# A change to a kernel

A Trainium2 kernel in raw Bass. Each change is traced through the code before it is run; then its result is given, and at the end why.

## The inputs

From the reference program:

~~~python
D_MODEL = 1024
BATCH = 1
SEQ = 256
DEPTH = 1
N_META = 16
NORM_EPS = 1e-6
DA_HEADS = 8
DA_HEAD_DIM = 64
DA_V_DIM = 2 * DA_HEAD_DIM
DA_QK = DA_HEADS * 2 * DA_HEAD_DIM
DA_V = DA_HEADS * DA_V_DIM
Q_BLOCK = 128
ALIBI_SLOPES = tuple(2.0 ** (-8.0 * (h + 1) / DA_HEADS) for h in range(DA_HEADS))
DN_HEADS = 8
DN_HEAD_DIM = 128
DN_QK = DN_HEADS * DN_HEAD_DIM
DN_V = DN_HEADS * DN_HEAD_DIM
DN_CONV = 4
DN_CHUNK = 64
N_GROUPS = 4
EXPERTS_PER_GROUP = 8
N_EXPERTS = N_GROUPS * EXPERTS_PER_GROUP
D_EXPERT = 256
TOP_K = 2
IN_SIZES = (DA_QK, DA_QK, DA_V, DN_QK, DN_QK, DN_V, DN_V, DN_HEADS, DN_HEADS, D_MODEL, D_MODEL)
IN_OFFSETS = tuple(int(s) for s in np.cumsum(IN_SIZES)[:-1])
W_IN_COLS = int(sum(IN_SIZES))
kernel_name = "hybrid_diffattn_gdn_hmoe_block"
F32 = jnp.float32
~~~

The reference program's inputs, by name, type and shape:

~~~text
x: float32 [1, 256, 1024]
meta_tokens: float32 [16, 1024]
norm1_w: float32 [1, 1024]
w_in: float32 [1, 1024, 9232]
lambda_q1: float32 [1, 64]
lambda_k1: float32 [1, 64]
lambda_q2: float32 [1, 64]
lambda_k2: float32 [1, 64]
da_subln_w: float32 [1, 128]
dn_conv_w: float32 [1, 4, 3072]
dn_A_log: float32 [1, 8]
dn_dt_bias: float32 [1, 8]
dn_norm_w: float32 [1, 128]
w_branch_attn: float32 [1, 1024, 1024]
w_branch_dn: float32 [1, 1024, 1024]
w_out: float32 [1, 1024, 1024]
norm2_w: float32 [1, 1024]
router_group_w: float32 [1, 1024, 4]
router_group_b: float32 [1, 4]
router_expert_w: float32 [1, 1024, 32]
router_expert_b: float32 [1, 32]
expert_w_gate: float32 [1, 32, 1024, 256]
expert_w_up: float32 [1, 32, 1024, 256]
expert_w_down: float32 [1, 32, 256, 1024]
final_norm_w: float32 [1024]
~~~

## The kernel

This version passes the check below. Parts that the changes do not touch are left out, as marked.

~~~python
from contextlib import ExitStack
import math
import concourse.bass as bass
from concourse import mybir
P = 128
D = 1024
NC = D // P
Q = P // 2
META = 16
SEQ = 256
L = META + SEQ
TT = SEQ // P
H = 8
SCALE = 64 ** -0.5
LAMBDA_INIT = 0.8 - 0.6 * math.exp(-0.3 * 0)
EPS = 1e-6
NEG = -1e30
CONV = 4
N_GROUPS, PER_GROUP, N_EXPERTS, D_EXPERT = 4, 8, 32, 256
EPB = 4
N_BATCH = N_EXPERTS // EPB
CAP = P // EPB
UNIT = 2048
SLOTS = 12
TWINS = (0, 1, 2, 3, 4, 5, 6, 8, 9, 10, 11)
NSS = 3 * H
F32 = mybir.dt.float32
F32R = mybir.dt.float32r
I32 = mybir.dt.int32
ALU = mybir.AluOpType
ACT = mybir.ActivationFunctionType
AX = mybir.AxisListType.X
W_COL = dict(aq=0, ak=1024, av=2048, dq=3072, dk=4096, dv=5120, gate=6144, ga=7184, gb=8208)
BA_COL = 7168
KINDS = ["ak", "av", "aq", "dq", "dk", "dv", "gate", "ga", "ya", "gb", "yd", "out"]
TILES = [(kind, j) for kind in KINDS for j in range(8)]
FIRST = {kind: 8 * i for i, kind in enumerate(KINDS)}
# ... lines 38 to 49 stand in the diff
N_UNITS = len(TILES) // 2
V_NORM1, V_SUBLN, V_DNW, V_NORM2, V_CONV = 0, 8, 9, 10, 18
N_VEC = V_CONV + CONV * 3 * H
def hybrid_block(nc, x, meta_tokens, norm1_w, w_in, lambda_q1, lambda_k1, lambda_q2, lambda_k2, da_subln_w,
                 dn_conv_w, dn_A_log, dn_dt_bias, dn_norm_w, w_branch_attn, w_branch_dn, w_out, norm2_w,
                 router_group_w, router_group_b, router_expert_w, router_expert_b, expert_w_gate,
                 expert_w_up, expert_w_down, final_norm_w, out, dbg=None):
    with ExitStack() as ctx:
        def sem(name):
            return ctx.enter_context(nc.semaphore(name))
        FLOATS = 53100
        base = -(-nc.sbuf_base // 64) * 64
        arena = nc.alloc_sbuf_tensor_at("arena", [P, FLOATS], F32, offset=base)
        bank = [ctx.enter_context(nc.psum_tensor(f"bank{i}", [P, 512], F32)) for i in range(8)]
        top = [0]
        def at(start, *shape):
            n = math.prod(shape)
            ap = arena[:, start:start + n]
            if len(shape) == 2:
                return ap.rearrange("p (a b) -> p a b", b=shape[1])
            if len(shape) == 3:
                return ap.rearrange("p (a b c) -> p a b c", b=shape[1], c=shape[2])
            return ap
        def rounded(name, start, a, b, kind=F32R):
            t = nc.alloc_sbuf_tensor_at(name, [P, a * b], kind, offset=base + 4 * start)
            return t[:, :].rearrange("p (a b) -> p a b", b=b)
        def new(*shape):
            start = top[0]
            top[0] += math.prod(shape)
            assert top[0] <= FLOATS, top[0]
            return at(start, *shape)
        ring = new(SLOTS, UNIT)
        w_hi = [rounded(f"w_hi{i}", TSLOTS * UNIT + i * D if i < NSPLIT else FREE * UNIT, NC, P) for i in range(NSPLIT + 1)]
        ring_lo = [rounded(f"ring_lo{i}", i * UNIT, NC, 2 * P) for i in range(TSLOTS)]
        ya_hi = rounded("ya_hi", YA_SLOT * UNIT, H, SEQ)
        out_hi = [rounded(f"out_hi{i}", OUT_HI[i] * UNIT, NC, 2 * P) for i in range(4)]
        out_lo = [ring_lo[(N_UNITS - 4 + i) % TSLOTS] for i in range(4)]
        spare = (YA_SLOT + 1) * UNIT
        gx, gs = at(spare, 2, SEQ), at(spare + 2 * SEQ, 2, SEQ)
        S = at(spare + 4 * SEQ, H, P)
# ... lines 90 to 141 left out
        q_sq = at(OUT_HI[1] * UNIT, H, SEQ)
# ... lines 143 to 213 left out
        tile_ready, tile_copied, mixed = sem("tile_ready"), sem("tile_copied"), sem("mixed")
# ... lines 215 to 222 left out
        out_hi_ready, out_lo_ready = sem("out_hi_ready"), sem("out_lo_ready")
# ... lines 224 to 242 left out
        branch_v = {k: w[0].rearrange("(c p) n -> p c n", p=P)
                    for k, w in (("ya", w_branch_attn), ("yd", w_branch_dn), ("out", w_out))}
# ... lines 245 to 250 left out
        def unit(u):
            return ring[:, u % TSLOTS, :].rearrange("p (c n) -> p c n", c=NC)
# ... lines 253 to 255 left out
        def split_source(eng, q):
            u, half = divmod(SPLIT[q], 2)
            eng.wait_ge(slot_in[u % TSLOTS], 16 * (u // TSLOTS + 1))
            return unit(u)[:, :, half * P:(half + 1) * P]
        def low_of(n):
            u, half = divmod(n, 2)
            return ring_lo[u % TSLOTS][:, :, half * P:(half + 1) * P]
        def split_high(q):
            src = split_source(nc.scalar, q)
            before = [p for p in range(q) if HI_OF[p] == HI_OF[q]]
            if before:
                nc.scalar.wait_ge(tile_ready, SPLIT[before[-1]] + 1)
            nc.scalar.activation(w_hi[HI_OF[q]], src, ACT.Copy).then_inc(w_hi_ready, 1)
        def split_low(q):
            src = split_source(nc.vector, q)
            nc.vector.wait_ge(w_hi_ready, q + 1)
            nc.vector.tensor_tensor(low_of(SPLIT[q]), src, w_hi[HI_OF[q]].bitcast(F32), ALU.subtract).then_inc(w_lo_ready, 1)
        def splits_at(n):
            if n not in SPLIT:
                return []
            return [q for q in SPLITS_AT[SPLIT.index(n)] if q < len(SPLIT)]
        def row(v, n):
            return v.rearrange("a n -> (a n)").unsqueeze(0).broadcast_to([P, n])
        def gate_up_in(s, odd):
            return gate_up_twin[s] if odd and s in TWINS else ring[:, s, :]
        def gate_up(s, odd):
            return gate_up_in(s, odd).rearrange("p (c f) -> p c f", c=NC)
        def down_in(e, odd):
            return down_twin[e] if odd and NC + e in TWINS else ring[:, NC + e, :]
        def down_of(e, odd):
            return down_in(e, odd).rearrange("p (c n) -> p c n", c=2)
        ARRIVAL = (2, 0, 1)
        TOKENS = [slice(META + t * P, META + (t + 1) * P) for t in range(TT)] + [slice(0, META)]
        BY_DVE = ("ya", "yd", "out")
        def wait_tile_out(eng, n):
            kind = TILES[n][0]
            same = [i for i in range(n + 1) if (TILES[i][0] in BY_DVE) == (kind in BY_DVE)]
            eng.wait_ge(mixed if kind in BY_DVE else tile_copied, len(same))
        ATT_UNITS = H * TT
# ... lines 295 to 304 stand in the diff
        def spread_bank(h):
            return bank[5 + h % 2]
        def merge_rows(a, width):
            return a.unsqueeze(2).broadcast_to([P, a.shape[1], width])
        TR = []
# ... lines 310 to 317 stand in the diff
        STEPS = ["s0", "s1", "s2", "s3", "s4", "s5", "s6", "s7", "t1", "x2", "t2", "x3", "t3", "v", "o", "q"]
        META_STEPS = ["s0", "s1", "s2", "s3", "s4", "s5", "s6", "s7", "w", "m"]
        GROUPS = [[("meta", 0, s)] for s in META_STEPS]
        for s in STEPS[:-1]:
            GROUPS.append([(0, 0, s), (0, 1, s)])
        GROUPS += [[(1, 0, "s0"), (1, 1, "s0")], [(0, 0, "q"), (0, 1, "q")]]
        for s in STEPS[1:]:
            GROUPS.append([(1, 0, s), (1, 1, s)])
        DN = [k for group in GROUPS for k in group]
        SIGNALS = {
            "dve": {"s0": ("masked", "a0"), "s1": ("a",), "s2": ("a16",), "s3": ("a2", "p"), "s4": ("a4",), "s5": ("a8",), "s6": ("t16",),
                    "s7": ("kd", "bv"), "t1": ("t32",), "x2": ("r",), "t2": ("t64",), "x3": ("x3",), "t3": ("t128",), "w": ("um",),
                    "m": ("m",), "o": ("state", "sumsq"), "q": ("normed",)},
            "act": {"s0": ("decay", "grow"), "s2": ("at",), "s3": ("a2",), "s4": ("a4",), "s5": ("a8",), "s7": ("x1", "tt"),
                    "x2": ("x2",), "v": ("v",), "m": ("m",), "o": ("sq", "kept"), "q": ("root",)},
            "pool": {"s2": ("q_scaled",), "s5": ("off",), "q": ("gated",)},
        }
        NOT_META, NOT_CHUNK, NOT_LAST = ("p", "grow", "x1", "q_scaled", "off"), ("bv",), ("kd", "state")
        def signals(engine, t, step):
            if engine == "pe":
                return [step]
            skip = NOT_META if t == "meta" else NOT_CHUNK + (NOT_LAST if t == TT - 1 else ())
            return [name for name in SIGNALS[engine].get(step, ()) if name not in skip]
        def count_of(engine, t, c, name):
            made = [(chunk, name_) for chunk, chain, step in DN if chain == c for name_ in signals(engine, chunk, step)]
            return made.index((t, name)) + 1
        def wait_dn(eng, engine, t, c, name):
            eng.wait_ge({"pe": dn_pe, "dve": dn_dve, "act": dn_act, "pool": dn_pool}[engine][c], count_of(engine, t, c, name))
        def small(c, i, half):
            return work[c][i].rearrange("p h (a e) -> p a (h e)", a=1)[:, 0, half * 4 * Q:(half + 1) * 4 * Q].rearrange("p (h e) -> p h e", e=Q)
        def diagonal(a, q):
            return a[q * Q:(q + 1) * Q, :, q * Q:(q + 1) * Q]
# ... lines 350 to 353 left out
        filler = list(range(FIRST["dq"] + SLOTS_A, FIRST["yd"] - AFTER))
        after = list(range(FIRST["yd"] - AFTER, FIRST["yd"]))
# ... lines 356 to 358 left out
        for i, group in enumerate(GROUPS):
            MIX_ORDER += [("dn", k) for k in group]
            if 2 <= i < H + 2:
                MIX_ORDER.append(("spread", i - 2))
# ... lines 363 to 369 left out
        for what in MIX_ORDER:
            if what[0] == "half":
                n, half = what[1]
                if half == 0:
                    BEHIND.append(("split", n))
                else:
                    held.append(("tile", n))
            elif what[0] == "spread":
                BEHIND.append(what)
            else:
                BEHIND += held
                BEHIND.append(what)
                held = []
                if len(META_STEPS) < steps_seen <= len(META_STEPS) + 4:
                    BEHIND.append(("ya_split", steps_seen - len(META_STEPS) - 1))
                if steps_seen == 0:
                    BEHIND.append(("roots", None))
                steps_seen += 1
        BEHIND += held
        for i, n in enumerate(after):
            MIX_ORDER.append(("tile", n))
            BEHIND += [("split", n)] + ([("result", i)] if i < 2 else []) + [("tile", n)]
        block = ctx.enter_context(nc.Block())
        @block.sync
        def _(sp):
            sp.dma_start(xin[0:META, 2, :], meta_tokens).then_inc(x_in[2], 16)
            def load_unit(first_expert, odd, s):
                signal = (twin_in if odd and s in TWINS else slot_in)[s]
                if s < NC:
                    e, m = divmod(s, 2)
                    src, dst = (w_gate_e, w_up_e)[m], gate_up_in(s, odd)
                else:
                    e = s - NC
                    src, dst = w_down_r, down_in(e, odd)
                sp.dma_start(dst, src[:, bass.ds(first_expert + e, 1), :].rearrange("p a x -> p (a x)")).then_inc(signal, 16)
            for t in range(TT):
                sp.dma_start(xin[:, t, :], x[0, t * P:(t + 1) * P, :]).then_inc(x_in[t], 16)
            for u in range(N_UNITS):
                kind, j = TILES[2 * u]
                if u >= TSLOTS:
                    sp.wait_ge(tile_ready, 2 * (u - TSLOTS) + 2)
                src = branch_v[kind] if kind in branch_v else w_in_v
                c0 = (0 if kind in branch_v else W_COL[kind]) + j * P
                sp.dma_start(unit(u), src[:, :, c0:c0 + 2 * P]).then_inc(slot_in[u % TSLOTS], 16)
                if u == TSLOTS - 1:
                    for i, v in enumerate((lambda_q1, lambda_k1, lambda_q2, lambda_k2)):
                        sp.dma_start(lam_in[:, i, :], row(v, 64)).then_inc(small_in, 16)
# ... lines 417 to 423 stand in the diff
                if u == N_UNITS - 3:
                    sp.wait_ge(tile_ready, FIRST["gb"] + 8)
                    for twin in (4, 5):
                        load_unit(EPB, True, twin)
                    for t in range(TT):
                        sp.dma_start(h_tok[:, t, :], x[0, t * P:(t + 1) * P, :]).then_inc(h_in, 16)
            load_unit(EPB, True, NC)
            sp.wait_ge(yd_lo_ready, 2)
            load_unit(EPB, True, NC - 2)
            sp.wait_ge(gate_ready, 3 * H)
            load_unit(0, False, SLOTS - 1)
            def wait_tiles(s):
                if s < TSLOTS:
                    sp.wait_ge(tile_ready, 2 * (N_UNITS - TSLOTS + s) + 2)
                else:
                    sp.wait_ge(tile_ready, FIRST["out"] + 2 * OUT_HI.index(s) + 2)
            out_slots = [u % TSLOTS for u in range(FIRST["out"] // 2, N_UNITS)]
            for s in range(TSLOTS):
                if s not in out_slots:
                    wait_tiles(s)
                    load_unit(0, False, s)
            sp.wait_ge(mixed, 2 * NC)
            for s in (0, 1):
                load_unit(EPB, True, s)
            for i, s in enumerate(out_slots):
                wait_tiles(s)
                load_unit(0, False, s)
                wait_tiles(OUT_HI[i])
                load_unit(0, False, OUT_HI[i])
            sp.wait_ge(tile_ready, len(TILES))
            for s in (2, 3, NC + 2):
                load_unit(EPB, True, s)
# ... lines 456 to 504 left out
        def _(pool):
# ... lines 506 to 610 left out
            pool.wait_ge(tile_ready, FIRST["gb"] + 8)
# ... lines 612 to 622 left out
        def _(pe):
# ... lines 624 to 628 left out
            for i, t in enumerate(ARRIVAL):
# ... lines 630 to 647 left out
            def tile(n, chunks=range(NC)):
                kind, j = TILES[n]
                u, half = divmod(n, 2)
                if n in SPLIT:
                    q = SPLIT.index(n)
                    hi, lo = w_hi[HI_OF[q]], low_of(n)
                if chunks[0] == 0:
                    if n in SPLIT:
                        wait_split(pe, q)
                    else:
                        pe.wait_ge(slot_in[u % TSLOTS], 16 * (u // TSLOTS + 1))
# ... lines 659 to 661 left out
                if kind == "out":
                    t, i = j % 2, j // 2
                    pe.wait_ge(out_lo_ready, i + 1)
                    for c in chunks:
                        if j == 0:
                            pe.wait_ge(mix_lo_ready, c + 1)
                        for k, (a, b) in enumerate(((mix_hi, out_hi), (mix_hi, out_lo), (mix_lo, out_hi))):
                            last = pe.matmul(ps[:, 0:SEQ], a[:, c, t * P:(t + 1) * P], b[i][:, c, :],
                                             start=(c == 0 and k == 0), stop=(c == NC - 1 and k == 2))
                else:
                    if kind == "yd":
# ... lines 673 to 679 left out
                    else:
                        s_hi, s_lo = (uT_hi, uT_lo) if kind in ("ak", "av", "dq", "dk", "dv") else (uT_hi[:, :, META:], uT_lo[:, :, META:])
                    for c in chunks:
                        for i, (a, b) in enumerate(((hi, s_hi), (hi, s_lo), (lo, s_hi))):
                            last = pe.matmul(ps[:, 0:b.shape[2]], a[:, c, :], b[:, c, :],
                                             start=(c == 0 and i == 0), stop=(c == NC - 1 and i == 2))
                if chunks[-1] == NC - 1:
                    last.then_inc(tile_ready, 1)
            def tr_free(key):
                k = TR_NO[key]
                if k:
                    pe.wait_ge(tr_copied, k)
            def tr_values(h, key, src, with_meta):
                tr_free(key)
# ... lines 694 to 698 left out
            def first_tile():
                pe.wait_ge(w_hi_ready, 1)
                pe.wait_ge(u_hi, 3)
                for i, (a, b) in enumerate(((w_hi[0], uT_hi), (low_of(0), uT_hi), (w_hi[0], uT_lo))):
# ... lines 703 to 706 left out
                last.then_inc(tile_ready, 1)
            for n in range(FIRST["aq"]):
# ... lines 709 to 723 left out
            tile(FIRST["aq"])
            wait_tile_out(pe, FIRST["aq"] - 1)
# ... lines 726 to 733 left out
            def att_scores(i):
                h, t = divmod(i, TT)
                nk = META + (t + 1) * P
                wait_tile_out(pe, FIRST["aq"] + h)
                if i:
                    pe.wait_ge(biased, i)
                for m in range(2):
                    half = slice(64 * m, 64 * m + 64)
                    last = pe.matmul(bank[2 + m][:, 0:nk], aqT[half, h, t * P:(t + 1) * P], akT[half, h, 0:nk],
                                     start=True, stop=True, tile_position=(64 * m, 0))
                last.then_inc(scores_ready, 1)
            def att_turn(i):
                h, t = divmod(i, TT)
                pe.wait_ge(w_ready, i + 1)
                tr_free(("w", i))
                w = prob[:, i % 2, 0, :]
                pe.transpose(bank[4][0:META, 0:P], w[:, 0:META], ident)
                for k in range(t + 1):
                    last = pe.transpose(bank[4][:, (k + 1) * P:(k + 2) * P], w[:, META + k * P:META + (k + 1) * P], ident)
                last.then_inc(tr_ready, 1)
            def att_out(i):
                h, t = divmod(i, TT)
                pe.wait_ge(tr_copied, TR_NO[("w", i)] + 1)
                if i == 0:
                    pe.wait_ge(gc_copied, 1)
                if t == 0 and h >= 2:
                    pe.wait_ge(o_copied, h - 1)
                    pe.wait_ge(osq_ready, h - 1)
                o = bank[5 + h % 2][:, t * P:(t + 1) * P]
                pe.matmul(o, v_meta[:, h, :], wT[:, i % 2, 0, :], start=True, stop=False)
                for k in range(t + 1):
                    last = pe.matmul(o, v_tok[:, k, h, :], wT[:, i % 2, 1 + k, :], start=False, stop=(k == t))
# ... lines 766 to 772 stand in the diff
                    pe.wait_ge(csq_ready, h + 1)
                    for t in range(TT):
                        k = 3 * P + t * H + h
                        last = pe.matmul(bank[4][:, k:k + 1], csq[:, h % 2, META + t * P:META + (t + 1) * P], ones[:, 0:1], start=True, stop=True)
                    last.then_inc(css_ready, 1)
                elif m == 11 + H:
                    pe.wait_ge(csq_ready, H + 1)
                    k = 3 * P + 2 * H
                    pe.matmul(bank[4][:, k:k + 1], ksq_meta, ones[:, 0:1], start=True, stop=True).then_inc(css_ready, 1)
            def att_ss(b):
                pe.wait_ge(osq_ready, 4 * (b + 1))
                for i in range(4):
                    last = pe.matmul(bank[7][32 * i:32 * i + 32, b * SEQ:(b + 1) * SEQ], one_of, osq[:, i, :],
                                     start=True, stop=True, tile_position=(0, 32 * i))
                last.then_inc(oss_ready, 1)
            def spread(h):
                if h == 0:
                    pe.wait_ge(rs_halved, 1)
                    pe.wait_ge(o_copied, H)
                    pe.wait_ge(osq_ready, H)
                elif h >= 2:
                    pe.wait_ge(qk_ready, h - 1)
                pe.matmul(spread_bank(h)[:, 0:SEQ], two_of[:, h % 4:h % 4 + 1].broadcast_to([P, P]), rs_halves[:, h // 4, :],
                          start=True, stop=True).then_inc(spread_ready, 1)
            for m in range(FIRST_SLOT, SLOTS_A):
                tile(FIRST["dq"] + m)
                if m == FIRST_SLOT:
                    decay_sums()
# ... lines 801 to 816 stand in the diff
                n = 1 if t == "meta" else 4
                need = lambda engine, *names: [wait_dn(pe, engine, t, c, name) for name in names]
                if (t, c, s) == DN[0]:
                    pe.wait_ge(tr_copied, len(TR))
                    pe.wait_ge(biased, ATT_UNITS)
                    pe.wait_ge(gate_cols, 2)
                    pe.wait_ge(k_meta, 1)
                def each(o, lhsT, rhs, start=True, stop=True):
                    for h in range(n):
                        last = pe.matmul(o[:, h, :], lhsT(h), rhs(h), start=start, stop=stop)
                    return last
                if t == "meta":
                    kT = lambda h: dkT_meta.rearrange("p h i -> p (h i)")
                    vT = lambda h: dvT_meta.rearrange("p h i -> p (h i)")
                    col = lambda h: g[:, 2 * H:2 * H + 1]
                    lower = tri16
                else:
                    cols = slice(META + t * P, META + (t + 1) * P)
                    kT = lambda h: dkT[:, 4 * c + h, cols]
                    qT = lambda h: dqT[:, 4 * c + h, cols]
                    col = lambda h: g[:, t * H + 4 * c + h:t * H + 4 * c + h + 1]
                    lower = tri
                buf = lambda i: (lambda h: w[i][:, h, :])
                Xs, Ys, Zs = (bank[2 + 3 * c + i][:, 0:4 * Q].rearrange("p (h i) -> p h i", h=4) for i in range(3))
                def both(o, lhsT, rhs, quarters=(0, 1)):
                    for h in range(n):
                        for q in quarters:
                            rows = slice(q * Q, (q + 1) * Q)
                            last = pe.matmul(o[rows, h, :], lhsT[rows, h, :], rhs[rows, h, :], start=True, stop=True,
                                             tile_position=(q * Q, q * Q))
                    return last
                T, TT_, X_ = small(c, 6, 0), small(c, 5, 1), small(c, 5, 0)
# ... lines 849 to 959 left out
            for n in range(FIRST["yd"], FIRST["out"]):
# ... lines 961 to 1006 left out
            def wait_weights(pair, odd, s):
                before = 16 * (N_UNITS // TSLOTS) if s < TSLOTS else 0
# ... lines 1009 to 1019 left out
            def batch(pair, odd, first=False, last_one=False):
# ... lines 1021 to 1035 left out
                for m, used in enumerate((gate_used, up_used)):
# ... lines 1037 to 1117 left out
        def _(act):
# ... lines 1119 to 1134 left out
            def token_root(t):
                rows = P if t < TT else META
                act.wait_ge(var_ready, ARRIVAL.index(t) + 1)
# ... lines 1138 to 1158 left out
            def tile_out(n):
# ... lines 1160 to 1162 left out
                act.wait_ge(tile_ready, n + 1)
# ... lines 1164 to 1172 left out
                elif kind == "aq":
                    last = act.activation(aqT[:, j, :], ps[:, 0:SEQ], ACT.Copy)
                elif kind in ("dq", "dk", "dv"):
# ... lines 1176 to 1179 left out
                    if c >= NACC + 16:
                        act.wait_ge(tr_copied, TR_NO[("dv", c - NACC - 16)] + 1)
# ... lines 1182 to 1184 left out
                else:
                    k = n - FIRST["gate"] if kind in ("gate", "ga") else n - FIRST["gb"] + 16
                    if k >= 2:
                        act.wait_ge(gate_ready, k - 1)
                    if kind == "gate":
# ... lines 1190 to 1192 left out
            def tr_out(key):
                act.wait_ge(tr_ready, TR_NO[key] + 1)
                kind, i = key
                ps = bank[4][:, :].rearrange("p (k e) -> p k e", e=P)
                if kind == "v":
                    act.activation(v_meta[0:META, i, :], ps[0:META, 0, :], ACT.Copy)
                    last = act.activation(v_tok[:, :, i, :], ps[:, 1:3, :], ACT.Copy)
                elif kind == "dv":
                    if i == 0:
                        act.wait_ge(g_ready, 1)
                    if i == 1:
                        link(act.activation(kcols[:, 0, :], bank[4][:, 3 * P:3 * P + NCOL], ACT.Copy))
                    for t in range(TT):
                        k = t * H + i
                        last = act.activation(dv_tok[:, t, i, :], ps[:, 1 + t, :], ACT.Copy, scale=beta[:, k:k + 1])
                else:
                    h, t = divmod(i, TT)
                    if i >= 2:
                        act.wait_ge(o_ready, i - 1)
                    act.activation(wT[0:META, i % 2, 0, :], ps[0:META, 0, :], ACT.Copy)
                    last = act.activation(wT[:, i % 2, 1:2 + t, :], ps[:, 1:2 + t, :], ACT.Copy)
                last.then_inc(tr_copied, 1)
            act.dma_start(w_ba, w_in_v[:, :, BA_COL:BA_COL + 16]).then_inc(wba_in, 16)
            split_high(0)
            for i, t in enumerate(ARRIVAL):
# ... lines 1218 to 1221 left out
            for n in range(FIRST["aq"] + 1):
# ... lines 1223 to 1225 left out
                if FIRST["av"] + 1 <= n <= FIRST["aq"]:
                    tr_out(("v", n - 1 - FIRST["av"]))
# ... lines 1228 to 1240 left out
            def att_sq(h):
                act.wait_ge(o_ready, 2 * h + 2)
                act.wait_ge(o_copied, h + 1)
                if h == 4:
                    act.wait_ge(oss_ready, 1)
                act.activation(osq[:, h % 4, :], bank[5 + h % 2][:, 0:SEQ], ACT.Square).then_inc(osq_ready, 1)
            def conv_sig(c):
                act.wait_ge(conv_ready, c + 1)
                if c >= 2:
                    act.wait_ge(silu_ready, c - 1)
                act.activation(sg[:, c % 2, :], acc[:, c % NACC, :], ACT.Tanh).then_inc(csig, 1)
            def conv_sq(c):
                act.wait_ge(silu_ready, c + 1)
                if c < H:
                    act.activation(q_sq[:, c, :], dqT[:, c, META:L], ACT.Square, scale=EPS ** 0.5 * P)
                    return
                h = c - H
                if h >= 2:
                    act.wait_ge(css_ready, h - 1)
                act.activation(csq[:, h % 2, META:L], dkT[:, h, META:L], ACT.Square).then_inc(csq_ready, 1)
            def key_roots():
                act.preload_act_table_set("natural_log_exp_and_others")
                link(act.activation(kcols[:, 1, :], kcols[:, 0, :], ACT.Ln, bias=c_eps))
                act.activation(kcols[:, 0, :], kcols[:, 1, :], ACT.Exp, scale=-0.5).then_inc(k_own, 1)
            def roots():
                act.wait_ge(oss_ready, 2)
                flat = rs_rows.rearrange("p b n -> p (b n)")
                link(act.activation(flat, bank[7][:, :], ACT.Ln, bias=c_mean_eps))
                link(act.activation(flat, flat, ACT.Exp, scale=-0.5, bias=c_rs))
                act.activation(rs_halves, rs_rows, ACT.Copy).then_inc(rs_ready, 1)
                act.preload_act_table_set("exp_and_others")
            for m in range(FIRST_SLOT, SLOTS_A):
                tile_out(FIRST["dq"] + m)
                if m == -4:
                    decay_exps()
                if 1 <= m <= 24:
                    conv_sig(m - 1)
                if 2 <= m < 16 + 2:
                    conv_sq(m - 2)
# ... lines 1280 to 1287 stand in the diff
                if 18 <= m < 26:
                    tr_out(("dv", m - 18))
                for q in splits_at(FIRST["dq"] + m):
# ... lines 1291 to 1298 stand in the diff
            def dn(t, c, s):
                w = work[c]
                X, Y, Z = (bank[2 + 3 * c + i][:, :].rearrange("p (h i) -> p h i", h=4) for i in range(3))
                Xs, Ys, Zs = (bank[2 + 3 * c + i][:, 0:4 * Q].rearrange("p (h i) -> p h i", h=4) for i in range(3))
                n = 1 if t == "meta" else 4
                done = lambda ins: ins.then_inc(dn_act[c], 1)
                if s == "s0":
                    wait_dn(act, "dve", t, c, "masked")
                    for h in range(n):
                        k = 2 * H if t == "meta" else t * H + 4 * c + h
                        last = act.activation(w[0][:, h, :], w[0][:, h, :], ACT.Exp, bias=ngc[:, k:k + 1])
                    done(last)
                    if t != "meta":
                        done(act.activation(w[7], X, ACT.Exp))
                elif s == "s2":
                    wait_dn(act, "pe", t, c, s)
                    done(act.activation(small(c, 6, 1)[:, 0:n, :], Ys[:, 0:n, :], ACT.Copy))
                elif s == "s3":
                    wait_dn(act, "pe", t, c, s)
                    if t == 1:
                        wait_dn(act, "pool", 0, c, "gated")
                    done(act.activation(small(c, 5, 0)[:, 0:n, :], Zs[:, 0:n, :], ACT.Copy))
                elif s in ("s4", "s5"):
                    wait_dn(act, "pe", t, c, s)
                    done(act.activation(small(c, 4 if s == "s4" else 5, 0)[:, 0:n, :], Xs[:, 0:n, :], ACT.Copy))
                elif s == "s7":
                    wait_dn(act, "pe", t, c, s)
                    if t == "meta":
                        for q in range(2):
                            last = act.activation(diagonal(w[0], q)[:, 0:n, :], Xs[q * Q:(q + 1) * Q, 0:n, :], ACT.Copy)
                        done(last)
                    else:
                        done(act.activation(small(c, 5, 0), Zs, ACT.Copy))
# ... lines 1332 to 1344 left out
                    done(act.activation(w[3], Y, ACT.Copy))
                elif s == "q":
                    if c == 0:
                        act.preload_act_table_set("natural_log_exp_and_others")
                    wait_dn(act, "pe", t, c, s)
                    link(act.activation(w[5], Z, ACT.Ln, scale=1.0 / P, bias=c_q))
                    done(act.activation(w[5], w[5], ACT.Exp, scale=-0.5))
            key_roots()
            for what, arg in BEHIND:
                if what == "roots":
                    roots()
                elif what == "split":
                    for q in splits_at(arg):
                        split_high(q)
                elif what == "tile":
                    tile_out(arg)
                elif what == "spread":
                    pass
                elif what == "ya_split":
                    heads = slice(2 * arg, 2 * arg + 2)
                    act.wait_ge(qk_ready, 2 * arg + 2)
                    act.activation(ya_hi[:, heads, :], yaT[:, heads, :], ACT.Copy).then_inc(ya_hi_ready, 1)
                elif what == "result":
                    wait_dn(act, "pool", TT - 1, arg, "gated")
                    for part in RESULTS[arg]:
                        last = act.activation(yd_hi[part], gateT[part], ACT.Copy)
                    last.then_inc(yd_hi_ready, 1)
                else:
                    dn(*arg)
            def mix_high(j):
                act.wait_ge(mixed, NC + j + 1)
                act.activation(mix_hi[:, j, :], mixT[:, j, :], ACT.Copy).then_inc(mix_hi_ready, 1)
# ... lines 1377 to 1383 stand in the diff
                    split_high(q)
                if j:
                    mix_high(j - 1)
                if j in (1, 5):
                    out_high(j // 4)
            out_high(2)
            mix_high(NC - 1)
            out_high(3)
            def root(into, ready, src, k):
                link(act.activation(into[:, k:k + 1], src[:, k:k + 1], ACT.Ln))
                act.activation(into[:, k:k + 1], into[:, k:k + 1], ACT.Exp, scale=-0.5).then_inc(ready, 1)
            act.preload_act_table_set("natural_log_exp_and_others")
            for i in range(4):
                act.wait_ge(mixed, 16 + 2 * (i + 1))
                for t in range(TT):
                    last = act.activation(junk[:, t * 256:(t + 1) * 256] if i % 2 else junk[:, 512 + t * 256:768 + t * 256],
                                          h_tok[:, t, i * 256:(i + 1) * 256], ACT.Square, accum_out=ssq_part[:, t, i:i + 1])
                link(last)
            act.wait_ge(act_step, n_step[0])
            act.sem_inc(ssq2_ready, 1)
            act.wait_ge(var2_ready, 1)
            link(act.activation(rstd[:, 0:TT], ssq[:, 0:TT], ACT.Ln))
            act.activation(rstd[:, 0:TT], rstd[:, 0:TT], ACT.Exp, scale=-0.5).then_inc(rstd2_ready, 1)
            act.wait_ge(rstd2_ready, 1)
            act.wait_ge(logits_ready, 1)
            for t in range(TT):
                act.activation(u2[:, t, :].rearrange("p (c q) -> p q c", c=NC), h_tok[:, t, :].rearrange("p (q c) -> p q c", c=NC),
                               ACT.Copy, scale=rstd[:, t:t + 1]).then_inc(u2_ready, 1)
            act.wait_ge(r_exp_in, 1)
            act.activation(gd, gd, ACT.Exp).then_inc(r_exp, 1)
            act.wait_ge(r_exp_in, 2)
            act.activation(sc[:, 4, :], sc[:, 4, :], ACT.Exp).then_inc(r_exp, 1)
# ... lines 1416 to 1460 left out
        def _(dve):
# ... lines 1462 to 1494 left out
            def low_of_tokens(t):
                dve.wait_ge(uT_ready, ARRIVAL.index(t) + 1)
                dve.wait_ge(u_hi, ARRIVAL.index(t) + 1)
                tt(uT_lo[:, :, TOKENS[t]], uT[:, :, TOKENS[t]], uT_hi[:, :, TOKENS[t]].bitcast(F32), ALU.subtract).then_inc(u_lo, 1)
            for i, t in enumerate(ARRIVAL):
# ... lines 1500 to 1554 left out
            for n in range(FIRST["aq"] + 1):
# ... lines 1556 to 1601 left out
            def weights_and_conv(i, m):
                if i is not None:
# ... lines 1604 to 1607 left out
                if i is not None:
# ... lines 1609 to 1615 left out
                if i is not None:
# ... lines 1617 to 1622 left out
            def tile_out(n):
                kind, j = TILES[n]
                ps = bank[n % 2][:, 0:SEQ]
                if kind in ("gate", "ga", "gb"):
                    k = n - FIRST["gate"] if kind in ("gate", "ga") else n - FIRST["gb"] + 16
                    wait_tile_out(dve, n)
                    s_ = gs[:, k % 2, :]
                    if kind == "gate":
                        last = stt(gateT[:, j, :], s_, 1.0, gx[:, k % 2, :], ALU.add, ALU.mult)
                    else:
                        last = ts({"ga": gaT, "gb": gbT}[kind][:, j, :], s_, 1.0, 0.5, ALU.add, ALU.mult)
                    last.then_inc(gate_ready, 1)
                    return
                dve.wait_ge(tile_ready, n + 1)
                if kind == "ya":
                    last = tt(gaT[:, j, :], ps, gaT[:, j, :], ALU.mult)
                elif kind == "yd":
                    link(tt(gbT[:, j, :], ps, gbT[:, j, :], ALU.mult))
                    last = tt(mixT[:, j, :], gaT[:, j, :], gbT[:, j, :], ALU.add)
                else:
                    if j == 0:
                        dve.wait_ge(h_in, 16 * TT)
                    piece = h_tok[:, j % 2, (j // 2) * 256:(j // 2 + 1) * 256]
                    last = tt(piece, ps, piece, ALU.add)
                last.then_inc(mixed, 1)
            def att_keep(h):
                dve.wait_ge(o_ready, 2 * h + 2)
                dve.tensor_copy(yaT[:, h, :], bank[5 + h % 2][:, 0:SEQ]).then_inc(o_copied, 1)
            def fold_keys():
                dve.wait_ge(k_own, 1)
                tt(nbk, nbeta, kcols[:, 0, :], ALU.mult)
                tt(nbegc, nbegc, kcols[:, 0, :], ALU.mult)
                tt(kdec, kdec, kcols[:, 0, :], ALU.mult)
                link(stt(ngc, kcols[:, 1, :], -0.5, ngc, ALU.mult, ALU.add))
            for m in range(FIRST_SLOT, SLOTS_A):
                weights_and_conv(unit_at(m - 1), m)
                if unit_at(m) is not None:
# ... lines 1660 to 1667 stand in the diff
                    decay_products()
                if m >= 24:
                    tile_out(FIRST["dq"] + m)
                    split_lows(FIRST["dq"] + m)
            fold_keys()
            def dn(t, c, s):
                w = work[c]
                n = 1 if t == "meta" else 4
                X, Y, Z = (bank[2 + 3 * c + i][:, :].rearrange("p (h i) -> p h i", h=4)[:, 0:n, :] for i in range(3))
                Xs, Ys, Zs = (bank[2 + 3 * c + i][:, 0:4 * Q].rearrange("p (h i) -> p h i", h=4)[:, 0:n, :] for i in range(3))
                k0 = 2 * H if t == "meta" else t * H + 4 * c
                hs = slice(4 * c, 4 * c + 4)
                per_head = lambda v, width: v[:, k0:k0 + n].unsqueeze(2).broadcast_to([P, n, width])
                each_head = lambda m: m.unsqueeze(1).broadcast_to([P, n, m.shape[1]])
                b = lambda i: w[i][:, 0:n, :]
                piece = lambda i, half: small(c, i, half)[:, 0:n, :]
                T = piece(6, 0)
                done = lambda ins: ins.then_inc(dn_dve[c], 1)
                of_pe = lambda: wait_dn(dve, "pe", t, c, s)
                if s == "s0":
                    of_pe()
                    done(tt(b(0), X, each_head(causal_add16 if t == "meta" else causal_add), ALU.add))
                    mark(tt(b(1), Y, each_head(strict), ALU.mult))
                    wait_dn(dve, "act", t, c, "decay")
                    follow()
                    done(tt(b(1), b(1), b(0), ALU.mult))
                elif s == "s1":
                    of_pe()
                    done(tt(piece(2, 0), Zs, per_head(nbk, Q), ALU.mult))
                elif s == "s2":
                    wait_dn(dve, "dve", t, c, "a")
                    if t == 1:
# ... lines 1700 to 1770 left out
            dve.wait_ge(tr_copied, len(TR))
# ... lines 1772 to 1803 left out
            for j in range(NC):
                split_lows(FIRST["yd"] + j)
                tile_out(FIRST["yd"] + j)
# ... lines 1807 to 1947 left out
def kernel(**inputs):
# ... lines 1949 to 1954 left out
    for name in _INS:
        a = _np.ascontiguousarray(inputs[name])
        arrays[f"in_{name}_dram"] = a
        args.append(nc.dram_tensor(f"in_{name}_dram", a.shape, _mybir.dt.from_np(a.dtype), kind="ExternalInput").ap())
    for i, (shape, dtype) in enumerate(_OUTS):
        dt = _mybir.dt.from_np(_np.dtype(dtype))
        args.append(nc.dram_tensor(f"out_{i}_dram", shape, dt, kind="ExternalOutput").ap())
# ... lines 1962 to 1965 left out
~~~

## The check

Each version is built for the chip and then run in the instruction-level simulator with its race detector on. The run must end, and the outputs must be finite and agree with the reference within bounds. A version can fail by a data race, a semaphore race, a deadlock, NaN or inf, wrong values, a read of memory that it has not written, or a refusal by the build. The simulator fills memory that was never written with NaN and refuses most reads of bytes that still belong to an earlier tile. The race detector takes semaphore waits and drains, with what follows from them, as order. Queue order serves between TensorE's matmuls and transposes, except in the row-tile case below; on another engine it does not order a compute instruction's write after an earlier compute instruction's read, whatever the distance. It also counts as data races, when nothing orders them, two engines on one PSUM bank and 32-partition quadrant, reads included; two matmuls from different row tiles of one tiling mode into one bank and quadrant; and two Pool instructions in which different Q7 cores both read or both write the same 16 partitions, the cores being counted from each operand's start partition. A wait on an engine's compute instruction covers its earlier compute instructions. Most reads of SBUF or PSUM bytes last written under another tensor's name are refused, padding included.

## Change 1, to the kernel above

~~~diff
--- before.py
+++ after.py
@@ -38,12 +38,15 @@
 SPLIT = [n for n, (kind, _) in enumerate(TILES) if kind != "out"]
 AHEAD = 2
 NSPLIT = AHEAD + 2
-LONG_LEAD = range(FIRST["aq"], FIRST["dv"] + 3)
+LONG_LEAD = range(FIRST["aq"], FIRST["gate"] + 6)
 SPLITS_AT = [[n + AHEAD] if n < LONG_LEAD.start or n >= LONG_LEAD.stop else [n + AHEAD + 1] for n in range(len(SPLIT))]
 SPLITS_AT[LONG_LEAD.start].insert(0, LONG_LEAD.start + AHEAD)
 SPLITS_AT[LONG_LEAD.stop] = []
 FIVE_UNTIL = LONG_LEAD.stop + AHEAD
-HI_OF = [q % (NSPLIT + 1) if q < FIVE_UNTIL else q % NSPLIT for q in range(len(SPLIT))]
+HI_OF = []
+for q in range(len(SPLIT)):
+    homes = range(NSPLIT + 1 if q < FIVE_UNTIL else NSPLIT)
+    HI_OF.append(min(homes, key=lambda i: max([p for p in range(q) if HI_OF[p] == i], default=i - NSPLIT - 1)))
 TSLOTS = 6
 YA_SLOT, FREE = TSLOTS + 4, TSLOTS + 3
 OUT_HI = (YA_SLOT, TSLOTS + 2, TSLOTS, TSLOTS + 1)
@@ -295,10 +298,12 @@
         SLOTS_A = 24 + 2
         UNIT_SLOT = [i - 7 for i in range(7)] + [2 * i for i in range(ATT_UNITS - 7)]
         FIRST_SLOT = UNIT_SLOT[0]
-        def unit_at(m):
-            return UNIT_SLOT.index(m) if m in UNIT_SLOT else None
+        TURN_SLOT = [m + (2 if i < 7 else 3) for i, m in enumerate(UNIT_SLOT)]
+        OUT_SLOT = [m + 1 for m in TURN_SLOT]
+        def unit_at(m, slots=UNIT_SLOT):
+            return slots.index(m) if m in slots else None
         def head_at(m):
-            i = unit_at(m)
+            i = unit_at(m, OUT_SLOT)
             return i // TT if i is not None and i % TT == TT - 1 else None
         def tap(k, c):
             return vec[:, V_CONV + k * 3 * H + c:V_CONV + k * 3 * H + c + 1]
@@ -310,8 +315,8 @@
         for h in range(H):
             TR.append(("v", h))
         for m in range(FIRST_SLOT, SLOTS_A):
-            if unit_at(m - 2) is not None:
-                TR.append(("w", unit_at(m - 2)))
+            if m in TURN_SLOT:
+                TR.append(("w", unit_at(m, TURN_SLOT)))
             if m >= 16 + 2 and m - 2 < 24:
                 TR.append(("dv", m - 2 - 16))
         TR_NO = {k: i for i, k in enumerate(TR)}
@@ -417,7 +422,7 @@
                     for t in range(TT):
                         sp.dma_start(dtb[:, t * H:(t + 1) * H], row(dn_dt_bias, H)).then_inc(small_in, 16)
                         sp.dma_start(eA[:, t * H:(t + 1) * H], row(dn_A_log, H)).then_inc(small_in, 16)
-                if u == FIRST["gate"] // 2 + 4:
+                if u == FIVE_UNTIL // 2 + 6:
                     sp.wait_ge(oss_ready, 2)
                     sp.wait_ge(css_ready, H + 1)
                     load_unit(0, False, FREE)
@@ -766,7 +771,7 @@
                 last.then_inc(o_ready, 1)
             def key_sums(m):
                 if 11 <= m <= 11 + H:
-                    turned = [key for key in TR if key[0] == "v" or key[0] == "w" and UNIT_SLOT[key[1]] + 2 < m or key[0] == "dv" and key[1] + 18 < m]
+                    turned = [key for key in TR if key[0] == "v" or key[0] == "w" and TURN_SLOT[key[1]] < m or key[0] == "dv" and key[1] + 18 < m]
                     pe.wait_ge(tr_copied, len(turned))
                 if 11 <= m < 11 + H:
                     h = m - 11
@@ -801,16 +806,16 @@
                 if unit_at(m) is not None:
                     att_scores(unit_at(m))
                 key_sums(m)
-                if unit_at(m - 2) is not None:
-                    att_turn(unit_at(m - 2))
+                if m in TURN_SLOT:
+                    att_turn(unit_at(m, TURN_SLOT))
                 if m >= 18 and m - 2 < 24:
                     h = m - 18
                     pe.wait_ge(silu_ready, m - 2 + 1)
                     tr_values(h, ("dv", h), acc[:, (m - 2) % NACC, :], False)
-                if unit_at(m - 3) is not None:
-                    att_out(unit_at(m - 3))
-                if head_at(m - 4) in (3, 7):
-                    att_ss(head_at(m - 4) // 4)
+                if m in OUT_SLOT:
+                    att_out(unit_at(m, OUT_SLOT))
+                if head_at(m - 2) in (3, 7):
+                    att_ss(head_at(m - 2) // 4)
             def dn(t, c, s):
                 w = work[c]
                 X, Y, Z = (bank[2 + 3 * c + i][:, :].rearrange("p (h i) -> p h i", h=4) for i in range(3))
@@ -1280,8 +1285,8 @@
                 if 18 <= m < 26:
                     act.wait_ge(silu_ready, m - 2 + 1)
                     act.activation(dvT_meta[:, m - 18, :], acc[:, (m - 2) % NACC, 0:META], ACT.Copy)
-                if unit_at(m - 2) is not None:
-                    tr_out(("w", unit_at(m - 2)))
+                if m in TURN_SLOT:
+                    tr_out(("w", unit_at(m, TURN_SLOT)))
                 if m == 18:
                     act.wait_ge(k_meta, 1)
                     act.activation(ksq_meta, dkT_meta.rearrange("p h i -> p (h i)"), ACT.Square).then_inc(csq_ready, 1)
@@ -1291,8 +1296,8 @@
                     split_high(q)
                 if unit_at(m) is not None:
                     att_exp(unit_at(m))
-                if head_at(m - 3) is not None:
-                    att_sq(head_at(m - 3))
+                if head_at(m) is not None:
+                    att_sq(head_at(m))
                 if m == 2:
                     act.wait_ge(const_ready, 1)
                     act.activation(two_of, pair_f[:, 0:4], ACT.Copy)
@@ -1377,7 +1382,8 @@
             def out_high(i):
                 u = FIRST["out"] // 2 + i
                 act.wait_ge(slot_in[u % TSLOTS], 16 * (u // TSLOTS + 1))
-                act.wait_ge(tile_ready, FIRST["yd"] + (0, 0, 6, 8)[i])
+                users = [n for n in SPLIT if HI_OF[n] // 2 == OUT_HI[i] - TSLOTS]
+                act.wait_ge(tile_ready, users[-1] + 1 if users else FIRST["yd"])
                 act.activation(out_hi[i], unit(u), ACT.Copy).then_inc(out_hi_ready, 1)
             for j in range(NC):
                 for q in splits_at(FIRST["yd"] + j):
@@ -1660,8 +1666,8 @@
                     att_bias(unit_at(m))
                 if m < 24:
                     split_lows(FIRST["dq"] + m)
-                if head_at(m - 3) is not None:
-                    att_keep(head_at(m - 3))
+                if head_at(m) is not None:
+                    att_keep(head_at(m))
                 if m == -6:
                     decay_sums()
                 if m == -2:
~~~

### Trace

1. Hunks, in diff order.
   - `LONG_LEAD` runs to `FIRST["gate"] + 6`; `HI_OF` becomes a least-recently-used choice (w_hi homes, ring slots 6, 7, 9).
   - `TURN_SLOT`, `OUT_SLOT` and a second argument of `unit_at` appear; `head_at` now counts from `OUT_SLOT`.
   - `TR` is filled by `TURN_SLOT` (bank 4, tr_ready, tr_copied).
   - The load of slot `FREE` moves to `u == FIVE_UNTIL // 2 + 6`.
   - `key_sums` counts turns by `TURN_SLOT`.
   - PE, ACT and DVE slot loops: turn, out, att_ss, att_sq and att_keep follow the new tables (banks 4 to 7, wT, osq).
   - `out_high` computes its tile_ready value.

2. Constants: ak 0, av 8, aq 16, dq 24, dv 40, gate 48, ya 64, yd 80, out 88. `SPLIT` is 0..87. LONG_LEAD goes from 16..42 to 16..53, and FIVE_UNTIL from 45 to 56. `SPLITS_AT[16]` = [18, 19], [53] = [56], [54] = [], [55] = [57], [56] = [58]. Each split from 18 up appears once and in order, so the counts `q + 1` on w_hi_ready still name the right split.

3. HI_OF by hand. The defaults -5, -4, -3, -2, -1 give homes 0..4 to q = 0..4, and then q % 5 up to q = 55 (home 0). Last uses are then 55, 51, 52, 53 for homes 0..3, and 54 for home 4. So 56→1, 57→2, 58→3, 59→0, 60→1, and so on, ending 84→1, 85→2, 86→3, 87→0. `first_tile` uses `w_hi[0]`, which is still HI_OF[0].

4. Can a split overwrite a home in use, or wait on a tile too far ahead? `nc.scalar.wait_ge(tile_ready, SPLIT[before[-1]] + 1)` names the real predecessor. At n = 30, q = 33 waits for tile 28; at n = 53, q = 56 waits for tile 51; at n = 57, q = 59 waits for tile 55; at n = 85, q = 87 waits for tile 83. The tile awaited is never later than n - 2, the same distance that lead 2 over four homes gave. For its bank PE needs the tile_out of n - 4 to finish n - 2, and that stands before the split of n in ACT's order, or in DVE's for the ya and yd tiles. The DVE read of the old home precedes its tile's matmuls through `wait_split`, whose body is left out, though `w_lo_ready` is its evident source.

5. Units for the earlier splits: q = 53 at n = 50 needs unit 26, whose load waits tile_ready 42; q = 56 at n = 53 needs unit 28, whose load waits 46. Both lie behind the tile in hand.

6. Slot 9. Home 4 is now used until tile 54. The load moves to u = 34, where `sp.wait_ge(tile_ready, 2 * (u - TSLOTS) + 2)` is 58, so tile 54 (count 55) is done. The waits on oss_ready 2 and css_ready 9 still stand before the load. At the old place, u = 28, the value 46 would have been too low; the move closes that.

7. `out_high`. For i = 0, OUT_HI is 10, users is empty, and the wait is 80 as before. For i = 2 (slot 6, homes 0 and 1) the last user is 87, wait 88. For i = 3 (slot 7, homes 2 and 3) the last user is 86, wait 87. Both cover the homes.

8. For i = 1, OUT_HI is 8 and the test becomes `HI_OF[n] // 2 == 2`, which matches home 4. That home lies in slot 9, not slot 8, so the wait falls from 80 to 55. Slot 8 holds `q_sq`, read in the chunk steps on lines left out. Is the overwrite now unordered? `out_high(1)` is called at j = 5, after `mix_high(4)` on the same engine, which does `act.wait_ge(mixed, NC + j + 1)` = 13. The 13th increment is DVE's tile_out(84), which waited tile_ready 85. All PE work before tile 84 is therefore ordered before the write, more than 80 gave. The weaker wait is redundant.

9. Does the 88 of `out_high(2)` deadlock? It stands after `mix_high(6)`, which already needs DVE's tile_out(86). Tile 87 needs split 87 (issued at j = 5) and bank 1 freed by tile_out(85), both earlier. Neither mix_high(7) nor out_hi_ready 3 is needed for a yd tile, and DVE's out_low(2), on lines left out, cannot precede tile_out(86) without having stuck before. It ends.

10. Slot tables. UNIT_SLOT = -7..-1, 0, 2, ..., 16. TURN_SLOT = -5..1, 3, 5, ..., 19. OUT_SLOT = -4..2, 4, 6, ..., 20. Units 0..6 keep their slots; later ones turn and leave one slot later. All lie below SLOTS_A = 26.

11. TR order: 8 v, w0..w14 by slot 17, dv0 at 18 (index 23), w15 (24) then dv1 (25) at 19; 32 in all. PE issues turn before dv, and ACT calls tr_out for w before dv, so both match. `key_sums(19)` expects 8 + 15 + 1 = 24 copies, a true prefix; `key_sums(12)` includes the turn of slot 11. ACT makes those copies in earlier slots, so bank 4 has no reader while PE writes it. kcols is read at dv1, after `key_sums(19)` in PE order, and PE's next write waits for that copy.

12. prob and wT: unit 9 is scored at slot 4, after turn(7) at 3; unit 8 at slot 2, after turn(6) at 1. The dense phase scores unit i + 2 ahead of turn(i), so the sparse phase asks less of any prob wait in the omitted att_bias. For wT, `act.wait_ge(o_ready, i - 1)` covers out(i - 2); for i = 15 that is out(13) at slot 16.

13. Out slots now coincide with unit slots 4, 6, ..., 16. Could ACT, DVE and PE wait in a ring? PE scores at m, then issues out; DVE does att_bias, split_lows, att_keep; ACT does split_high, att_exp, att_sq. Each waits only on something issued earlier in the others' slot m or before: att_out needs ACT's tr_out of slot m - 1, and att_keep needs att_out. No ring forms.

14. Banks 5 and 6: att_out(10) at slot 10 needs o_copied and osq_ready 4, made at slot 4. att_ss(0) falls at slot 6, after att_sq(3) at 4; att_sq(4) at slot 8 waits oss_ready 1. att_ss(1) falls at 22, after att_sq(7) at 20, so oss_ready reaches 2 before `roots`. ACT reads an o bank only after `o_copied`, so the two readers do not overlap.

15. ACT's dv wait `TR_NO[("dv", c - NACC - 16)] + 1` is on its own copies. dv0 is copied at slot 18, w15 and dv1 at 19, so the prefix moves in step. Pool's loop is left out; the printed lines show no use of the altered helpers there.

16. Forecast: every moved wait appears to keep its order. The riskiest new access is out_hi[1] over q_sq with its wait lowered to 55, closed by `act.wait_ge(mixed, NC + j + 1)` in mix_high(4). Next is the load of slot 9, closed by tile_ready 58 at u = 34. A pass is expected, with some doubt from the omitted lines.

Verdict before the run: it passes the check (chance of passing: 88 in 100).

### Result

The version passed the check.

## Why change 1 passed

A near version failed with a data race:

~~~text
RaceCondition: Single-core race (core 0)
WRITE(out_hi2_64) without proper synchronization with prior op READ(w_hi0_50) which is PE instruction #3080, but this WRITE is only synchronized with PE instructions through #3078.
Prior Instruction I-4288 :  PE Matmult out=[dt.float32@bank1_set:[[512, 128], [1, 256]]] in=[dt.float32r@yd_lo_73_set:[[2048, 128], [1, 256]], dt.float32r@w_hi0_50_set:[[1024, 128], [1, 128]]] start_tensor_calc=False stop_tensor_calc=False tile_size=(128, 128) tile_position=(0, 0) 
[cut]
~~~

From that version to this one:

~~~diff
--- before.py
+++ after.py
@@ -1383,5 +1383,6 @@
                 u = FIRST["out"] // 2 + i
                 act.wait_ge(slot_in[u % TSLOTS], 16 * (u // TSLOTS + 1))
-                act.wait_ge(tile_ready, FIRST["yd"] + (0, 0, 6, 8)[i])
+                users = [n for n in SPLIT if HI_OF[n] // 2 == OUT_HI[i] - TSLOTS]
+                act.wait_ge(tile_ready, users[-1] + 1 if users else FIRST["yd"])
                 act.activation(out_hi[i], unit(u), ACT.Copy).then_inc(out_hi_ready, 1)
             for j in range(NC):
~~~

The place that could most easily break is the write of `out_hi[2]` into ring slot 6, where homes 0 and 1 of `w_hi` live. Under the least-recently-used `HI_OF`, tile 87 takes home 0, whereas the old q % 4 put it in home 3. PE therefore still reads slot 6 in the very last yd tile. The line that keeps order is `act.wait_ge(tile_ready, users[-1] + 1 if users else FIRST["yd"])`, which gives 88 for i = 2.

The near version kept `FIRST["yd"] + (0, 0, 6, 8)[i]`, which is 86. That was right for the old rotation, where slot 6 was last read by tile 85. With the new one, `mix_high(6)` ahead of it adds only tile 86. The message names a write of `out_hi2_64` against a PE read of `w_hi0_50` with the `yd_lo` operand and output in bank 1: an odd yd tile, likely 87.

The deciding rule comes from the message and the code: ACT's write needs a semaphore wait that covers PE's last read of those bytes. In this version slots 6, 7 and 8 get their wait from `HI_OF` itself: 88 for slot 6, 87 for slot 7, 55 for slot 8, which no home occupies.

On a chip. No chip run of this version is shown, and a pass in the simulator leaves that open.

The trace in hindsight. The forecast was right. Step 7 decided it, with step 3's 87→0: "the last user is 87, wait 88" is exactly what the near version lacked. One false step: 11 says "kcols is read at dv1", but `act.activation(kcols[:, 0, :], bank[4]...` writes kcols there and reads bank 4. Step 16 named `out_hi[1]` as riskiest; the run that failed raced on `out_hi2`. The other counts recheck: 54 and 56, 58 at u = 34, 32 entries of `TR`, slots 19 and 20 for the last unit. Steps 4, 8, 9, 12, 13 and 15 leaned partly on left-out lines (`wait_split`, the q_sq readers, out_low, `att_bias`, Pool); the pass settles those doubts for the simulator only.

To carry over. When a change alters how buffers rotate through shared slots, recompute for each slot the last reader and compare it with every constant wait that guards the slot's next use.
